# A change to a kernel

A Trainium2 kernel in Tile for eight cores. Each change is traced through the code before it is run; then its result is given, and at the end why.

## The inputs

From the reference program:

~~~python
D_MODEL = 1024
BATCH = 1
SEQ = 512
DEPTH = 2
CHUNK = 64
N_HEADS_M = 4
DH_M = 256
W_M = N_HEADS_M * DH_M
CONV_W = 4
N_HEADS_A = 8
DH_A = 128
W_A = N_HEADS_A * DH_A
N_HEADS_IDX = 8
DH_IDX = 64
IDX_W_SCALE = (N_HEADS_IDX ** -0.5) * (DH_IDX ** -0.5)
TOPK_MAX = 256
Q_BLOCK = 128
D_FF = 2816
ROPE_THETA = 10000.0
EPS = 1e-6
NEG = -1e30
FORGET_BIAS_LO = 3.0
FORGET_BIAS_HI = 6.0
SPLITS = (W_M, W_M, W_M, W_M, N_HEADS_M, N_HEADS_M, W_A, DH_A, DH_A,
          N_HEADS_IDX * DH_IDX, N_HEADS_IDX, DH_IDX, D_MODEL, D_MODEL)
N_IN = sum(SPLITS)
OFF_F = 4 * W_M + N_HEADS_M
kernel_name = 'hybrid_mlstm_dsa_sandwich_block'
_drawn_inputs = setup_float32
def setup_float32(seed: int = 0) -> dict:
    key = jax.random.key(0)
    ks = jax.random.split(key, 16)
    def nrm(k, shape, scale):
        return jax.random.normal(k, shape, jnp.float32) * scale
    def gain(k, shape):
        return 1.0 + 0.05 * jax.random.normal(k, shape, jnp.float32)
    b_in = nrm(ks[6], (DEPTH, N_IN), 0.02)
    b_in = b_in.at[:, OFF_F:OFF_F + N_HEADS_M].add(
        jnp.linspace(FORGET_BIAS_LO, FORGET_BIAS_HI, N_HEADS_M, dtype=jnp.float32))
    return {
        'x': nrm(ks[0], (BATCH, SEQ, D_MODEL), 1.0),
        'norm_mix_pre': gain(ks[1], (DEPTH, D_MODEL)),
        'norm_mix_post': gain(ks[2], (DEPTH, D_MODEL)),
        'norm_ffn_pre': gain(ks[3], (DEPTH, D_MODEL)),
        'norm_ffn_post': gain(ks[4], (DEPTH, D_MODEL)),
        'w_in': nrm(ks[5], (DEPTH, D_MODEL, N_IN), D_MODEL ** -0.5),
        'b_in': b_in,
        'conv_qk': nrm(ks[7], (DEPTH, CONV_W, 2 * W_M), CONV_W ** -0.5),
        'norm_mlstm_head': gain(ks[8], (DEPTH, W_M)),
        'norm_idx_k': gain(ks[9], (DEPTH, DH_IDX)),
        'w_branch_mlstm': nrm(ks[10], (DEPTH, W_M, D_MODEL), W_M ** -0.5),
        'w_branch_attn': nrm(ks[11], (DEPTH, W_A, D_MODEL), W_A ** -0.5),
        'w_out': nrm(ks[12], (DEPTH, D_MODEL, D_MODEL), D_MODEL ** -0.5),
        'w_ffn_gate': nrm(ks[13], (DEPTH, D_MODEL, D_FF), D_MODEL ** -0.5),
        'w_ffn_up': nrm(ks[14], (DEPTH, D_MODEL, D_FF), D_MODEL ** -0.5),
        'w_ffn_down': nrm(ks[15], (DEPTH, D_FF, D_MODEL), D_FF ** -0.5),
    }
def setup_float32(seed=0):
    import zlib
    import numpy as np
    out = dict(_drawn_inputs(seed))
    spreads = {}
    factors = {}
    for name, (base, spread) in spreads.items():
        noise = np.random.default_rng([zlib.crc32(name.encode()), seed]).standard_normal(out[name].shape)
        drawn = base * np.exp(spread * noise) if base else spread * noise
        out[name] = __import__('jax').numpy.asarray(drawn.astype(out[name].dtype))
    for name, factor in factors.items():
        out[name] = (out[name] * factor).astype(out[name].dtype)
    return out
def setup_inputs():
    return {k: jnp.asarray(v).astype(jnp.bfloat16) for k, v in setup_float32(0).items()}
~~~

## The kernel

This version passes the check below. Parts that the changes do not touch are left out, as marked.

~~~python
import contextlib
import math
import numpy as np
import ml_dtypes
import concourse.bass as bass
from concourse import mybir
from concourse.replica_groups import get_cc_xor_peer_info
BF = mybir.dt.bfloat16
F32 = mybir.dt.float32
ALU = mybir.AluOpType
ACTF = mybir.ActivationFunctionType
AX = mybir.AxisListType
G8 = [list(range(8))]
S = 512
DEPTH = 2
EPS = 1e-6
NEG = -1e30
OFF_MQ, OFF_MK, OFF_MV, OFF_MO = 0, 1024, 2048, 3072
OFF_IF = 4096
OFF_AQ = 4104
OFF_AK = 5128
OFF_GM = 5968
KVW = 840
IDX_W_SCALE = (8 ** -0.5) * (64 ** -0.5)
C8 = ("core_a", "core_b", "hbm")
CH = [q * 2 + j for j in range(2) for q in range(4)]
def input_shard_spec():
    return {
        "x": (None, C8, None),
        "w_ffn_gate": (None, None, C8),
        "w_ffn_up": (None, None, C8),
        "w_ffn_down": (None, C8, None),
    }
def _rope_table(dim):
    half = dim // 2
    inv = 10000.0 ** (-np.arange(half, dtype=np.float32) / np.float32(half))
    ang = np.arange(S, dtype=np.float32)[:, None] * inv[None, :].astype(np.float32)
    c, s = np.cos(ang).astype(np.float32), np.sin(ang).astype(np.float32)
    return np.concatenate([c, c], 1), np.concatenate([-s, s], 1)
def kernel(tc, ins, outs):
# ... lines 41 to 62 left out
    NB = bf_np.shape[1]
# ... lines 64 to 74 left out
    with (
# ... lines 76 to 78 left out
        tc.sbuf_pool(name="work", bufs=1) as tp,
        tc.psum_pool(name="ps", bufs=5) as pp,
        tc.psum_pool(name="pst", bufs=2) as pt,
        tc.psum_pool(name="psw", bufs=1) as pw,
    ):
        def psum(name, shape=(128, 512)):
            return pp.tile(list(shape), F32, name=name, tag="acc")
        def psum_t(shape, dt, name):
            return pt.tile(shape, dt, name=name, tag="tr")
        def f32w(name, shape=(128, 512)):
            return tp.tile(list(shape), F32, name=name, tag="f32w", bufs=4)
        tiles_of, dgs_of = {}, {}
        def small(name, shape, dt=F32, bufs=2):
            tiles_of[name] = t_ = tp.tile(list(shape), dt, name=name, tag=name, bufs=bufs)
            return t_
        def act_set(name):
            tc.keep_in_program_order(nc.scalar.preload_act_table_set(name))
        def warm(n, w=384):
            for _ in range(n):
                tc.keep_in_program_order(nc.tensor.matmul(idle[:, 0:w], lhsT=EYE, rhs=bc[:, 0:w], start=True, stop=True))
        EXP_SET = "exp_and_others"
        class InOrder:
            def __init__(self, eng):
                self.eng, self.last = eng, None
            def __getattr__(self, name):
                def issue(*a, **k):
                    with contextlib.ExitStack() as st:
                        if self.last is not None:
                            st.enter_context(tc.issue_after(self.last))
                        r = getattr(self.eng, name)(*a, **k)
                    self.last = r.ins
                    return r
                return issue
        pool, stream = InOrder(nc.gpsimd), InOrder(nc.sync)
        MANUAL = {mybir.EngineType.PE, mybir.EngineType.Activation, mybir.EngineType.DVE}
        LN_SET, RSQ_SET, SILU_SET = "natural_log_exp_and_others", "abs_reciprocal_sqrt_and_small", "silu_and_others"
        def exchange(dst, src, pattern, gather, stream):
            with tc.collective(replica_groups=G8, shared_outs=[dst], sems=1, stream=stream) as cc:
                (recv,) = cc.sems
                kw = dict(repeat=pattern) if gather else dict(rearrange=pattern)
                cc.remote_dma_broadcast_einops(dst, src, remote_sem=recv, **kw)
                cc.wait_inc(recv, 16, acquire=[dst])
        def pair_exchange(dst, src, stream):
            with tc.collective(replica_groups=G8, shared_outs=[dst], sems=1, stream=stream) as cc:
                (recv,) = cc.sems
                for arm in tc.SwitchCoreId([mybir.EngineType.Pool], n=128):
                    peer = get_cc_xor_peer_info(arm.logical, 1, node_id_4=arm.node_id_4)
                    cc.remote_dma(dst, src, remote_sem=recv, pid=peer.peer_pid, routing_id=peer.peer_routing_id, dma_engine_mask=peer.peer_dma_mask)
                cc.wait_inc(recv, 16, acquire=[dst])
        def load(dst, src):
            stream.dma_start(out=dst, in_=src)
        def load_cols(dst, src, step):
            for k in range(0, dst.shape[1], step):
                load(dst[:, k:k + step, :], src[:, k:k + step, :])
        x_in = tp.tile([64, 1024], BF, name="x_in", tag="f32w", bufs=4)
        load(x_in[:], ins["x"][0])
        bc = cp.tile([128, NB], BF, name="bc")
        blk = lambda i: bc[:, i * 128:(i + 1) * 128]
        EYE, ONES1024, ONES, ONES256, HEYE = (blk(i) for i in range(5))
        SEL = [blk(5), blk(6)]
        ROLL = blk(7)
        CAT, SAT = bc[:, 1024:1536], bc[:, 1536:2048]
        nc.scalar.dma_start(out=bc[:, 0:384], in_=bf_d[:, 0:384])
        idle = pw.tile([128, 512], F32, name="idle", tag="idle")
        grow = cp.tile([48, 128], BF, name="grow")
        rope = cp.tile([128, 384], F32, name="rope")
        CI, SI, CA, SA = rope[:, 0:64], rope[:, 64:128], rope[:, 128:256], rope[:, 256:384]
        nik_all = cp.tile([64, DEPTH, 64], BF, name="nik_all")
# ... lines 147 to 150 left out
        brow = cp.tile([1, DEPTH, KVW + 8], BF, name="brow")
        nc.scalar.dma_start(out=grow[0:16, :], in_=ins["norm_mix_pre"][:, :].rearrange("l (c p) -> (l c) p", p=128))
        fc = cp.tile([128, 576], F32, name="fc")
        gpost = cp.tile([128, DEPTH, 256], BF, name="gpost")
        TOKQ = fc[:, 448:576]
        EYEF, SELQ, TRIM, SWAP = fc[:, 0:128], fc[:, 128:192], fc[:, 192:320], fc[:, 320:448]
        NORMS = ("norm_mix_pre", "norm_ffn_pre", "norm_ffn_post")
        def indexer_weights(l):
            wl = ins["w_in"][l].rearrange("(k p) c -> p k c", p=128)
            w_kv = wp.tile([128, 8, KVW + 8], BF, name="w_kv")
            load_cols(w_kv[:, :, 256:KVW], wl[:, :, OFF_AK + 256:OFF_AK + KVW], 1)
            load(w_kv[:, :, KVW:KVW + 8], wl[:, :, OFF_IF:OFF_IF + 8])
            return w_kv
        w_kv0 = indexer_weights(0)
        load(brow[:, :, 0:KVW], ins["b_in"][:, OFF_AK:OFF_AK + KVW].unsqueeze(0))
        load(brow[:, :, KVW:KVW + 8], ins["b_in"][:, OFF_IF:OFF_IF + 8].unsqueeze(0))
        ones_row = bc[0:1, 256:384]
        sel = cp.tile([4, 129], F32, name="sel")
        adm = cp.tile([128, 256], F32, name="adm")
        selb = cp.tile([4, 128], BF, name="selb")
        kcs = cp.tile([64, DEPTH, 128], F32, name="kcs")
        NP = 30
        prow = cp.tile([32, 128], BF, name="prow")
        pcol = cp.tile([128, NP], F32, name="pcol")
        gcol = cp.tile([128, 48], F32, name="gcol")
        PR = {}
        epsc = cp.tile([128, 1], F32, name="epsc")
        nc.vector.memset(epsc[:], EPS)
        l16 = cp.tile([128, 1], F32, name="l16")
        nc.vector.memset(l16[:], math.log(16.0))
        leps = cp.tile([128, 1], F32, name="leps")
        nc.vector.memset(leps[:], math.log(EPS / 2))
        ones4 = cp.tile([4, 1], F32, name="ones4")
        nc.vector.memset(ones4[:], 1.0)
        def key_tables(l_, eng):
            n_ = nik_all[:, l_, :]
            eng.tensor_tensor(out=kcs[:, l_, 0:64], in0=CI[0:64], in1=n_, op=ALU.mult)
            eng.tensor_tensor(out=kcs[:, l_, 64:96], in0=SI[0:64, 0:32], in1=n_[:, 32:64], op=ALU.mult)
            eng.tensor_tensor(out=kcs[:, l_, 96:128], in0=SI[0:64, 32:64], in1=n_[:, 0:32], op=ALU.mult)
        pid = nc.sync.partition_id()
        def more_constants():
            load(fc[:, 0:192], f32_d[:, 0:192])
            load(rope[0:64, 128:384], rope_d[bass.ds(pid * 64, 64), 128:384])
# ... lines 194 to 225 left out
        def param_cols():
            ppr = psum_t([128, NP], BF, "ppr")
            nc.tensor.transpose(ppr[:], prow[0:NP, :], EYE[0:NP, 0:NP])
            nc.scalar.copy(out=pcol[:], in_=ppr[:])
        nmh = cp.tile([128, DEPTH], BF, name="nmh")
        gcol0 = cp.tile([128, 16], F32, name="gcol0")
        def gain_cols(dst, n, copy=nc.vector.tensor_copy):
            pg_ = psum_t([128, n], BF, "pgc")
            nc.tensor.transpose(pg_[:], grow[0:n, :], EYE[0:n, 0:n])
            copy(out=dst[:].rearrange("p (n j q) -> p n j q", j=2, q=4), in_=pg_[:].rearrange("p (n q j) -> p n j q", j=2, q=4))
        def gain(i, l):
            r = i * 16 + l * 8
            src = gcol0 if i == 0 else gcol
            return src[:, r:r + 8].unsqueeze(2).broadcast_to([128, 8, 32])
        def col(*key):
            return pcol[:, PR[key]:PR[key] + 1]
        xT = [ap.tile([128, 8, 32], F32, name=f"xT{hf}") for hf in range(2)]
        px = psum_t([128, 8, 64], BF, "px")
        for kk in range(8):
            nc.tensor.transpose(px[:, kk, :], x_in[:, CH[kk] * 128:(CH[kk] + 1) * 128], EYE[0:64, 0:64])
        for hf in range(2):
# ... lines 247 to 249 left out
        def square(src, hf):
            sq = small(f"sq{hf}", [128, 8, 32], BF, 1)
            nc.scalar.activation(out=sq[:], in_=src, func=ACTF.Square)
            return sq
        def inv_rms(sq, hf):
            pr = psum_t([128, 32], F32, "pr")
            for kk in range(8):
                nc.tensor.matmul(pr[:], lhsT=ONES1024, rhs=sq[:, kk, :], start=kk == 0, stop=kk == 7)
            rs = small(f"rs{hf}", [128, 32], F32, 1)
            nc.scalar.activation(out=rs[:], in_=pr[:], func=ACTF.Abs_reciprocal_sqrt, bias=epsc[:])
            return rs[:].unsqueeze(1).broadcast_to([128, 8, 32])
        def norm_in(zT, hf, g_post):
            sq = square(zT, hf)
            zg = small(f"zg{hf}", [128, 8, 32], F32, 1)
            nc.vector.tensor_tensor(out=zg[:], in0=zT, in1=g_post, op=ALU.mult)
            return zg, sq
        def norm_add(zg, sq, hf, dst):
            rs = inv_rms(sq, hf)
            nc.vector.tensor_tensor(out=zg[:], in0=zg[:], in1=rs, op=ALU.mult)
            nc.vector.tensor_tensor(out=dst, in0=xT[hf][:], in1=zg[:], op=ALU.add)
        def rope_apply(dst, src, Ct, St, n, d, P0, P1, name, eng=nc.vector):
            h = d // 2
            a = tp.tile([128, n, d], F32, name=f"ra{name}", tag=f"ra{n}_{d}")
            b = tp.tile([128, n, d], F32, name=f"rb{name}", tag=f"rb{n}_{d}")
            P = P1 - P0
            cb = Ct[P0:P1].unsqueeze(1).broadcast_to([P, n, d])
            eng.tensor_tensor(out=a[P0:P1], in0=src, in1=cb, op=ALU.mult)
            s1 = St[P0:P1, 0:h].unsqueeze(1).broadcast_to([P, n, h])
            s2 = St[P0:P1, h:d].unsqueeze(1).broadcast_to([P, n, h])
            eng.tensor_tensor(out=b[P0:P1, :, 0:h], in0=src[:, :, h:d], in1=s1, op=ALU.mult)
            eng.tensor_tensor(out=b[P0:P1, :, h:d], in0=src[:, :, 0:h], in1=s2, op=ALU.mult)
            eng.tensor_tensor(out=dst, in0=a[P0:P1], in1=b[P0:P1], op=ALU.add)
        hT = ap.tile([128, 8, 64], BF, name="hT")
        hTlo = ap.tile([128, 8, 64], BF, name="hTlo")
        def layer_pre(l, hf, h_all, zT_fn=None, g_post=None):
            hp_ = ap.tile([128, 8, 32], BF, name=f"hp{hf}")
# ... lines 286 to 306 left out
        def gathered(name):
            return ap.tile([128, 2, 8, 8, 32], BF, name=name, tag="h_all")
        act_set(RSQ_SET)
        h_all = gathered("h_all0")
        pre = [layer_pre(0, hf, h_all) for hf in range(2)]
        for hf in (0, 1, 0, 1):
            next(pre[hf], None)
        for l in range(DEPTH):
# ... lines 315 to 320 left out
            w_m = wp.tile([128, 8, 512], BF, name="w_m", tag="w_m")
            def load_m(i, o):
                load_cols(w_m[:, :, i * 128:(i + 1) * 128], wl[:, :, bass.ds(o + pid * 128, 128)], 2)
# ... lines 324 to 326 left out
            w_ag = wp.tile([128, 8, 384], BF, name="w_ag", tag="w_ag")
            w_aq, w_g = w_ag[:, :, 0:128], w_ag[:, :, 128:384]
            w_bm, w_ba, w_o = (wp.tile([128, 8, 1024], BF, name=n_) for n_ in ("w_bm", "w_ba", "w_o"))
            def load_square(w_, src):
                for k in range(8):
                    for c in range(2):
                        load(w_[:, k, c * 512:(c + 1) * 512], src[l, k * 128:(k + 1) * 128, c * 512:(c + 1) * 512])
            def load_early():
                load_m(1, OFF_MK)
                load_cols(w_aq, wl[:, :, bass.ds(OFF_AQ + pid * 128, 128)], 2)
            def load_late():
                if l == 0:
                    late_constants(1)
                load_m(2, OFF_MV)
                if l == 0:
                    late_constants(2)
                load_m(3, OFF_MO)
                for i in range(2):
                    load_cols(w_g[:, :, i * 128:(i + 1) * 128], wl[:, :, bass.ds(OFF_GM + i * 1024 + pid * 128, 128)], 2)
            def load_squares():
                load_square(w_ba, ins["w_branch_attn"])
                load_square(w_bm, ins["w_branch_mlstm"])
            def load_ffn():
                w_f2 = wp.tile([128, 8, 704], BF, name="w_f2", tag="w_m")
                w_fg, w_fu = w_f2[:, :, 0:352], w_f2[:, :, 352:704]
                load_cols(w_fg, ins["w_ffn_gate"][l].rearrange("(k p) c -> p k c", p=128), 1)
                load_cols(w_fu, ins["w_ffn_up"][l].rearrange("(k p) c -> p k c", p=128), 1)
                w_fd = wp.tile([128, 3, 1024], BF, name="w_fd", tag="w_ag")
                for kt in range(3):
                    r = 128 if kt < 2 else 96
                    for c in range(2):
                        load(w_fd[:r, kt, c * 512:(c + 1) * 512], ins["w_ffn_down"][l, kt * 128:kt * 128 + r, c * 512:(c + 1) * 512])
                return w_f2, w_fd
            if l > 0:
                load_squares()
                load_m(0, OFF_MQ)
                load_early()
            def own_mm(dst, w, c0, c1, n, idx=False):
                srcs = [hT] + ([hTlo] if (hp and idx) else [])
                for si, src in enumerate(srcs):
                    for kk in range(8):
                        for g, c in enumerate((c0, c1)):
                            nc.tensor.matmul(dst[g * 64:(g + 1) * 64], lhsT=src[:, kk, :], rhs=w[:, CH[kk], c:c + n], start=si == 0 and kk == 0, stop=False)
                for g, c in enumerate((c0, c1)):
                    nc.tensor.matmul(dst[g * 64:(g + 1) * 64], lhsT=ones_row[:, 0:64], rhs=brow[0:1, l, c:c + n], start=False, stop=True)
            def proj(name, w, c0, ps_=None, k0=0, k1=8):
                ps_ = ps_ or psum(name)
                for kk in range(k0, k1):
                    nc.tensor.matmul(ps_[:], lhsT=w[:, CH[kk], c0:c0 + 128], rhs=h_all[:, :, :, kk, :], start=kk == 0, stop=kk == 7)
                return ps_[:].rearrange("p (h r t) -> p h r t", h=2, t=32)
            def nat(t_):
                return t_.rearrange("p (r h t) -> p h r t", h=2, t=32)
            qkT = ap.tile([128, 2, 2, 512], BF, name="qkT", tag="qkT")
            pres = {}
            def conv_weights(l_, i):
                dg = small(f"dg{i}", [128, 4, 128], BF, 1)
                for j in range(4):
                    c_ = col(("cq", "ck")[i], l_, j)
                    if l_ == 0:
                        nc.scalar.activation(out=dg[:, j, :], in_=EYE, func=ACTF.Copy, scale=c_)
                    else:
                        pool.tensor_scalar_mul(out=dg[:, j, :], in0=EYE, scalar1=c_)
                dgs_of[l_, i] = dg
            def qk_evac(i, pq):
                pre = small("pre", [128, 516], BF)
                nc.gpsimd.memset(pre[:, 0:4], 0.0)
                nc.scalar.activation(out=nat(pre[:, 4:516]), in_=pq, func=ACTF.Identity, bias=col(("mq", "mk")[i], l, 0))
                pres[i] = pre
            def qk_conv(i):
                dg, pre = dgs_of[l, i], pres[i]
                pc = psum("pc")
                for j in range(4):
                    nc.tensor.matmul(pc[:], lhsT=dg[:, j, :], rhs=pre[:, 1 + j:513 + j], start=j == 0, stop=j == 3)
                nc.scalar.activation(out=qkT[:, 0, i, :], in_=pc[:], func=ACTF.Silu)
# ... lines 401 to 427 left out
            ki4 = tp.tile([64, 4, 64], BF, name="ki4")
# ... lines 429 to 440 left out
            NK = 2 if hp else 1
# ... lines 442 to 444 left out
            kip = tp.tile([128, 2, 64], BF, name="kip")
            nc.scalar.copy(out=kip[:, 0:NK], in_=ptk[:, 0:NK])
            kv_all = ap.tile([128, 4, 8, 64], BF, name="kv_all", tag="kv_all")
# ... lines 448 to 459 left out
            if hp:
                qir = tp.tile([128, 4, 64], F32, name="qir", tag="qir")
                rope_apply(qir[:], piq[:, 0:256].rearrange("p (n d) -> p n d", n=4), CI, SI, 4, 64, 0, 128, "qi")
                qi2 = tp.tile([128, 4, 2, 64], BF, name="qi2")
                nc.vector.tensor_copy(out=qi2[:, :, 0, :], in_=qir[:])
                nc.vector.tensor_tensor(out=qi2[:, :, 1, :], in0=qir[:], in1=qi2[:, :, 0, :], op=ALU.subtract)
            else:
                qi2 = tp.tile([128, 2, 2, 64], BF, name="qi2")
# ... lines 468 to 471 left out
            wsel = tp.tile([128, 4, 64], F32 if hp else BF, name="wsel")
# ... lines 473 to 479 left out
            if_all = ap.tile([4, 2, 8, 64], F32, name="if_all", tag="if_all")
            exchange(if_all[:], ifp[:], "R p j t -> S p j R t", True, "if")
            NQ = qi2.shape[1]
            qiT = tp.tile([128, 4, 128], BF, name="qiT")
            pqi = psum_t([128, 4, 128], BF, "pqi")
            for j in range(NQ):
                nc.tensor.transpose(pqi[:, j, :], qi2[:, j, :, :], EYE)
            nc.scalar.copy(out=qiT[:, 0:NQ], in_=pqi[:, 0:NQ])
            bo2 = small("bo2", [128, 5])
            def half_biases():
                pool.tensor_scalar_mul(out=bo2[:, 4:5], in0=col("aq", l, 0), scalar1=128 ** -0.5)
                pool.tensor_scalar_mul(out=bo2[:, 0:1], in0=col("mo", l, 0), scalar1=0.5)
                pool.tensor_scalar_mul(out=bo2[:, 2:3], in0=col("gm", l, 0), scalar1=0.5)
                pool.tensor_scalar_mul(out=bo2[:, 3:4], in0=col("ga", l, 0), scalar1=0.5)
            if l > 0:
                half_biases()
            def key_value():
                pkv = psum("pkv")
                own_mm(pkv[:, 0:128], w_kv, 0, 128, 128)
                return pkv
            def key_rope(pkv):
                kf = tp.tile([64, 128], F32, name="kf", tag="qir")
                nc.scalar.copy(out=kf[:], in_=pkv[0:64, 0:128])
                kv_tok = tp.tile([128, 128], BF, name="kv_tok")
                nc.scalar.copy(out=kv_tok[64:128, :], in_=pkv[64:128, 0:128])
                rope_apply(kv_tok[0:64, :].unsqueeze(1), kf[:].unsqueeze(1), CA, SA, 1, 128, 0, 64, "k", pool)
                return kv_tok
            if l > 0:
                kv_tok = key_value()
            if l == 0:
                kv_tok = key_rope(key_value())
            rowA = ap.tile([4, 2, 512], F32, name="rowA", tag="zp0")
            rowM = ap.tile([4, 512], F32, name="rowM", tag="em")
            rowC = ap.tile([4, 2, 512], BF, name="rowC")
            ir = if_all[:, 0, :, :].rearrange("p r t -> p (r t)")
            fr = if_all[:, 1, :, :].rearrange("p r t -> p (r t)")
            nc.vector.tensor_tensor_scan(out=rowA[:, 0, :], data0=ones4[:, 0:1].broadcast_to([4, 512]), data1=fr, initial=0.0, op0=ALU.mult, op1=ALU.add)
            nc.vector.tensor_tensor_scan(out=rowM[:], data0=fr, data1=ir, initial=0.0, op0=ALU.add, op1=ALU.max)
            def decay_rows():
                pool.tensor_tensor(out=rowC[:, 0, :], in0=rowM[:], in1=rowA[:, 0, :], op=ALU.subtract)
                pool.tensor_tensor(out=rowA[:, 1, :], in0=ir, in1=rowA[:, 0, :], op=ALU.subtract)
            def floor_rows():
                pool.tensor_tensor(out=rowM[:], in0=rowA[:, 0, :], in1=rowC[:, 0, :], op=ALU.add)
            kiA = ki_all[:, 0, :, :].rearrange("p r t -> p (r t)")
            kiB = ki_all[:, 1, :, :].rearrange("p r t -> p (r t)")
            psS = psum("psS")
            rls = []
            def head_sum(j):
                for kh in range(2):
                    nc.tensor.matmul(psS[kh * 64:(kh + 1) * 64, 0:256], lhsT=wsel[:, j, :], rhs=rls[j][:, kh * 256:(kh + 1) * 256], start=j == 0, stop=j == 3)
            for j in range(4):
                psc = psum("psc")
                if hp:
                    nc.tensor.matmul(psc[:], lhsT=qiT[:, j, :], rhs=kiA, start=True, stop=False)
                    nc.tensor.matmul(psc[:], lhsT=qiT[:, j, :], rhs=kiB, start=False, stop=True)
                else:
                    rr = slice((j % 2) * 64, (j % 2) * 64 + 64)
                    nc.tensor.matmul(psc[:], lhsT=qiT[rr, j // 2, :], rhs=kiA[rr], start=True, stop=True)
                rl = f32w("rl") if hp else tp.tile([128, 512], BF, name="rl", tag="f32w", bufs=4)
                nc.scalar.activation(out=rl[:], in_=psc[:], func=ACTF.Relu)
                rls.append(rl)
                if hp and j >= 2:
                    head_sum(j - 2)
            if hp:
                head_sum(2)
                head_sum(3)
            else:
                pkv = key_value()
                head_sum(0)
                head_sum(1)
                head_sum(2)
                head_sum(3)
                kv_tok = key_rope(pkv)
            act_set(SILU_SET)
            sc = ap.tile([128, 256], F32, name="sc")
            nc.vector.tensor_tensor(out=sc[:], in0=psS[:, 0:256], in1=adm[:], op=ALU.add)
            wk = ap.tile([128, 256], F32, name="wk")
            top = ap.tile([128, 128], F32, name="top")
# ... lines 558 to 563 left out
            if l == 0:
                param_cols()
                half_biases()
                pool.tensor_copy(out=selb[:], in_=sel[:, 0:128])
                conv_weights(0, 0)
            pq0 = proj("pq", w_m, 0)
            qk_evac(0, pq0)
            if l == 0:
                conv_weights(0, 1)
            decay_rows()
            pq1 = proj("pq", w_m, 128)
            qk_evac(1, pq1)
            kvp = tp.tile([128, 2, 64], BF, name="kvp")
            ptv = psum_t([128, 2, 64], BF, "ptv")
            nc.tensor.transpose(ptv[:], kv_tok[:], EYE)
            nc.scalar.copy(out=kvp[:], in_=ptv[:])
            exchange(kv_all[:, 0:2], kvp[:], "R p j t -> S p j R t", True, "kv")
            kT = kv_all[:, 0, :, :].rearrange("p r t -> p (r t)")
            pM = psum("pM")
            nc.tensor.matmul(pM[:], lhsT=selb[:], rhs=rowC[:, 0, :], start=True, stop=True)
            qk_conv(0)
            Mb = ap.tile([128, 512], F32, name="Mb", tag="Mb")
            nc.scalar.activation(out=Mb[:], in_=pM[:], func=ACTF.Identity, bias=l16[:])
            Md = ap.tile([128, 4, 128], F32, name="Md", tag="Md")
# ... lines 588 to 590 left out
            act_set(EXP_SET)
            paq = proj("paq", w_aq, 0)
            aqb = tp.tile([128, 512], BF, name="aqb", tag="aqb")
            nc.scalar.activation(out=nat(aqb[:]), in_=paq, func=ACTF.Identity, scale=128 ** -0.5, bias=bo2[:, 4:5])
            pa = psum_t([128, 4], F32, "pa")
            for t in range(4):
                nc.tensor.matmul(pa[:, t:t + 1], lhsT=rowA[:, 1, t * 128:(t + 1) * 128], rhs=sel[:, 128:129], start=True, stop=True)
            acol = small("acol", [128, 4])
            nc.scalar.copy(out=acol[:], in_=pa[:])
            prl = psum("prl")
            nc.tensor.matmul(prl[:], lhsT=ROLL, rhs=aqb[:], start=True, stop=True)
            aq1 = tp.tile([128, 512], BF, name="aq1", tag="aq1")
            pool.tensor_tensor(out=aq1[:], in0=aqb[:], in1=CAT, op=ALU.mult)
            aq2 = tp.tile([128, 512], BF, name="aq2")
            nc.scalar.copy(out=aq2[:], in_=prl[:])
            pool.tensor_tensor(out=aq2[:], in0=aq2[:], in1=SAT, op=ALU.mult)
            qa = ap.tile([128, 8, 64], BF, name="qa")
            pool.tensor_tensor(out=qa[:].rearrange("p s t -> p (s t)"), in0=aq1[:], in1=aq2[:], op=ALU.add)
            q_all = ap.tile([128, 8, 64], BF, name="q_all")
# ... lines 610 to 613 left out
            def ml_decay(st):
                W = 512 - st * 128
                dw = f32w("dw")
                nc.scalar.activation(out=dw[:, 0:128], in_=Md[:, st, :], func=ACTF.Exp, scale=-1.0, bias=acol[:, st:st + 1])
                if W > 128:
                    nc.scalar.activation(out=dw[:, 128:W], in_=Mb[:, st * 128 + 128:512], func=ACTF.Exp, scale=-1.0, bias=acol[:, st:st + 1])
                dws[st] = dw
            def ml_score(st):
                W = 512 - st * 128
                pS = psum("pS")
                for d in range(2):
                    nc.tensor.matmul(pS[:, 0:W], lhsT=qkT[:, d, 1, st * 128:(st + 1) * 128], rhs=qkT[:, d, 0, st * 128:512], start=d == 0, stop=d == 1)
                sb = small("sb", [128, 512], BF)
                nc.scalar.copy(out=sb[:, 0:W], in_=pS[:, 0:W])
                sT = small("sT", [128, 512], BF, 4)
                pool.tensor_tensor(out=sT[:, 0:W], in0=sb[:, 0:W], in1=dws[st][:, 0:W], op=ALU.mult)
                sTs[st] = sT
            acc = {}
            def ml_sum(st):
                W = 512 - st * 128
                if st == 0:
                    acc["n"], acc["d"] = psum("pn"), psum("pd")
                sT = sTs[st]
                nc.tensor.matmul(acc["n"][:, st * 128:512], lhsT=vt[:, st, :], rhs=sT[:, 0:W], start=st == 0, stop=st == 3)
                nc.tensor.matmul(acc["d"][:, st * 128:512], lhsT=ONES, rhs=sT[:, 0:W], start=st == 0, stop=st == 3)
            vA = ap.tile([128, 4, 128], BF, name="vA")
            def attn_v():
                pva = psum_t([128, 4, 128], BF, "pva")
                for j in range(4):
                    nc.tensor.transpose(pva[:, j, :], kv_all[:, 1, 2 * j:2 * j + 2, :], EYE)
                return pva
            def den_floor():
                pem = psum("pem")
                nc.tensor.matmul(pem[:], lhsT=selb[:], rhs=rowC[:, 1, :], start=True, stop=True)
                return pem
            gps = {}
            def gate_mm(i, w_, c0, k0, k1):
                if k0 == 0:
                    gps[i] = psum("pg")
                for kk in range(k0, k1):
                    nc.tensor.matmul(gps[i][:], lhsT=w_[:, CH[kk], c0:c0 + 128], rhs=h_all[:, :, :, kk, :], start=kk == 0, stop=kk == 7)
            def gate_src(i):
                return gps[i][:].rearrange("p (h r t) -> p h r t", h=2, t=32)
            ml_decay(0)
            ml_decay(1)
            gate_mm("o", w_m, 384, 0, 4)
            vf = tp.tile([128, 512], BF, name="vf", tag="vf")
            nc.scalar.activation(out=nat(vf[:]), in_=pvf, func=ACTF.Identity, bias=col("mv", l, 0))
            ml_decay(2)
            ml_decay(3)
            pvt = psum_t([128, 4, 128], BF, "pvt")
            for t in range(4):
                nc.tensor.transpose(pvt[:, t, :], vf[:, t * 128:(t + 1) * 128], EYE)
            vt = ap.tile([128, 4, 128], BF, name="vt")
            nc.scalar.copy(out=vt[:], in_=pvt[:])
            ml_score(0)
            psw = psum_t([128, 128], F32, "psw")
            nc.tensor.matmul(psw[:], lhsT=SWAP, rhs=top[:], start=True, stop=True)
            mm2 = tp.tile([128, 128], F32, name="mm2")
            nc.vector.scalar_tensor_tensor(out=mm2[:], in0=psw[:], scalar=-1e29, in1=top[:, ::-1], op0=ALU.max, op1=ALU.max)
            thr = small("thr", [128, 1])
            nc.vector.tensor_reduce(out=thr[:], in_=mm2[:], axis=AX.X, op=ALU.min)
            mb = ap.tile([128, 256], BF, name="mb")
            nc.vector.tensor_scalar(out=mb[:], in0=sc[:], scalar1=thr[:], scalar2=NEG, op0=ALU.is_lt, op1=ALU.mult)
            for st in range(1, 4):
                ml_score(st)
            pva = attn_v()
            nc.vector.tensor_copy(out=vA[:], in_=pva[:])
            nc.scalar.activation(out=rowC[:, 1, :], in_=rowM[:], func=ACTF.Exp, scale=-2.0, bias=leps[0:4])
            PT = [ap.tile([128, 4, 2, 128], BF, name=f"PT{a}") for a in range(2)]
            haT = [ap.tile([128, 4, 64], BF, name=f"haT{a}") for a in range(2)]
            pls, pes = {}, {}
            def attn_logits(g):
                pl = psum("pl")
                for kh in range(2):
                    c = slice(kh * 256, (kh + 1) * 256)
                    nc.tensor.matmul(pl[:, c], lhsT=q_all[:, 2 * g:2 * g + 2, :], rhs=kT[:, c], start=True, stop=False)
                    nc.tensor.matmul(pl[:, c], lhsT=SEL[kh], rhs=mb[:], start=False, stop=True)
                pls[g] = pl
            def attn_exp(g):
                pl = pls[g]
                nb = small("nb", [128, 1], F32, 4)
                nc.vector.tensor_reduce(out=nb[:], in_=pl[:], axis=AX.X, op=ALU.max, negate=True)
                pe = small("pe", [128, 512], BF, 4)
                sm = small("sm", [128, 1], F32, 4)
                nc.scalar.activation(out=pe[:], in_=pl[:], func=ACTF.Exp, bias=nb[:], accum_out=sm[:])
                pes[g] = (pe, sm)
            def attn_scale(g):
                pe, sm = pes[g]
                ri = small("ri", [128, 1])
                nc.vector.reciprocal(out=ri[:], in_=sm[:])
                nc.vector.tensor_scalar_mul(out=pe[:], in0=pe[:], scalar1=ri[:])
            def attn_transpose(g):
                t_ = psum_t([128, 4, 128], BF, "PTp")
                for s_ in range(4):
                    nc.tensor.transpose(t_[:, s_, :], pes[g][0][:, s_ * 128:(s_ + 1) * 128], EYE)
                nc.vector.tensor_copy(out=PT[g // 2][:, :, g % 2, :], in_=t_[:])
            def attn_pv(a):
                pho = psum("pho")
                for st in range(4):
                    nc.tensor.matmul(pho[:, 0:256], lhsT=vA[:, st, :], rhs=PT[a][:, st, :, :], start=st == 0, stop=st == 3)
                nc.vector.tensor_copy(out=haT[a][:].rearrange("p k t -> p (k t)"), in_=pho[:, 0:256])
            gp = ap.tile([128, 8, 2, 64], BF, name="gp")
            def gate_act(i):
                gth = f32w("gth")
                nc.scalar.activation(out=nat(gth[:]), in_=gate_src(i), func=ACTF.Tanh, scale=0.5, bias=bo2[:, 2 + i:3 + i])
                pool.tensor_scalar(out=gp[:, :, i, :], in0=gth[:].rearrange("p (s t) -> p s t", s=8), scalar1=0.5, scalar2=0.5, op0=ALU.mult, op1=ALU.add)
            pool.tensor_scalar_mul(out=bo2[:, 1:2], in0=nmh[:, l:l + 1], scalar1=0.5)
            for g in range(4):
                attn_logits(g)
            gate_mm("o", w_m, 384, 4, 8)
            attn_exp(0)
            attn_exp(1)
            attn_exp(2)
            attn_scale(0)
            attn_exp(3)
            og = ap.tile([128, 512], F32, name="og")
            nc.scalar.activation(out=nat(og[:]), in_=gate_src("o"), func=ACTF.Tanh, scale=0.5, bias=bo2[:, 0:1])
            pool.tensor_scalar(out=og[:], in0=og[:], scalar1=1.0, scalar2=bo2[:, 1:2], op0=ALU.add, op1=ALU.mult)
            for st in range(4):
                ml_sum(st)
            pn, pd = acc["n"], acc["d"]
            attn_scale(1)
            attn_transpose(0)
            un = tp.tile([128, 512], BF, name="un", tag="vf")
            nc.scalar.copy(out=un[:], in_=pn[:])
            usp = ap.tile([128, 8, 2, 64], BF, name="usp", tag="aq2")
            pool.tensor_tensor(out=usp[:, :, 0, :], in0=og[:].rearrange("p (r t) -> p r t", t=64), in1=un[:].rearrange("p (r t) -> p r t", t=64), op=ALU.mult)
            p2 = f32w("p2")
            nc.scalar.activation(out=p2[:], in_=pd[:], func=ACTF.Square, scale=math.sqrt(EPS / 2))
            attn_scale(2)
            attn_transpose(1)
            pem = den_floor()
            d2 = tp.tile([128, 512], BF, name="d2", tag="aqb")
            nc.vector.tensor_tensor(out=d2[:], in0=p2[:], in1=pem[:], op=ALU.max)
            sqn = tp.tile([128, 512], BF, name="sqn", tag="aq1")
            nc.scalar.activation(out=sqn[:], in_=pn[:], func=ACTF.Square)
            gate_mm(0, w_g, 0, 0, 4)
            attn_scale(3)
            attn_transpose(2)
            attn_transpose(3)
            pq2 = psum("pq2")
            nc.tensor.matmul(pq2[:], lhsT=ONES256, rhs=sqn[:], start=True, stop=False)
            nc.tensor.matmul(pq2[:], lhsT=EYE, rhs=d2[:], start=False, stop=True)
            nc.scalar.copy(out=usp[:, :, 1, :], in_=pq2[:].rearrange("p (r t) -> p r t", t=64))
            us_all = ap.tile([128, 8, 2, 64], BF, name="us_all")
            exchange(us_all[:], usp[:], "R p S e t -> S p R e t", False, "u")
            gate_mm(0, w_g, 0, 4, 8)
            gate_act(0)
            gate_mm(1, w_g, 128, 0, 8)
            gate_act(1)
            attn_pv(0)
            attn_pv(1)
            g_all = ap.tile([128, 8, 2, 64], BF, name="g_all")
            exchange(g_all[:], gp[:], "R p S g t -> S p R g t", False, "g")
            act_set(RSQ_SET)
            if l == 0:
                key_tables(1, pool)
                gain_cols(gcol, 48, nc.scalar.copy)
            def quarter_mm(pb, w_, src, k0=0, k1=8):
                for k in range(k0, k1):
                    lhs, row = src(k)
                    for q in range(4):
                        nc.tensor.matmul(pb[q * 32:(q + 1) * 32, 0:256], lhsT=lhs, rhs=w_[:, row, q * 256:(q + 1) * 256], start=k == 0, stop=k == 7, tile_position=(0, q * 32))
                return pb
            gv = g_all[:].rearrange("p (q j) g t -> p g j q t", j=2)
            yT = [ap.tile([128, 8, 32], BF, name=f"yT{hf}") for hf in range(2)]
            pbs = {}
            def branch_mm(hf, bi, k0=0, k1=8):
                ts = slice(hf * 32, (hf + 1) * 32)
                if k0 == 0:
                    pbs[hf, bi] = psum("pb")
                if bi == 0:
                    quarter_mm(pbs[hf, bi], w_bm, lambda k: (um[hf][:, k // 2, k % 2, :], k), k0, k1)
                else:
                    quarter_mm(pbs[hf, bi], w_ba, lambda k: (haT[k // 4][:, k % 4, ts], k), k0, k1)
# ... lines 790 to 806 left out
            def mixer_out(hf):
# ... lines 808 to 831 left out
                fp = ap.tile([128, 8, 32], BF, name=f"fp{hf}")
# ... lines 833 to 837 left out
            tot = tp.tile([128, 4, 64], F32, name="tot")
            nc.vector.tensor_tensor(out=tot[:], in0=sv[:, :, 0, :], in1=sv[:, :, 1, :], op=ALU.add)
            nc.scalar.activation(out=tot[:], in_=tot[:], func=ACTF.Abs_reciprocal_sqrt)
            um = [ap.tile([128, 4, 2, 32], BF, name=f"um{hf}") for hf in range(2)]
# ... lines 842 to 864 left out
            gT = [ap.tile([128, 3, 256], BF, name=f"gT{hf}", tag=("Mb", "Md")[hf]) for hf in range(2)]
            def ffn_up(hf):
                def up_mm(ps, c0, m, p0, t0, tn):
                    for kk in range(8):
                        nc.tensor.matmul(ps[p0:p0 + m, 0:tn], lhsT=w_f2[:, CH[kk], c0:c0 + m], rhs=f_all[:, hf, t0 // 32:(t0 + tn) // 32, kk, :], start=kk == 0, stop=kk == 7, tile_position=(0, p0))
                def glu(ps_g, ps_u, pg, pu, m, po, ft, t0, tn):
                    sg = f32w("sg", (128, 256))
                    nc.scalar.activation(out=sg[po:po + m, 0:tn], in_=ps_g[pg:pg + m, 0:tn], func=ACTF.Silu)
                    nc.vector.tensor_tensor(out=gT[hf][po:po + m, ft, t0:t0 + tn], in0=sg[po:po + m, 0:tn], in1=ps_u[pu:pu + m, 0:tn], op=ALU.mult)
# ... lines 874 to 890 left out
            z_alls = [ap.tile([128, 8, 8, 32], BF, name=f"z_all{hf}", tag=("qkT" if hf == 0 else "kv_all")) for hf in range(2)]
            def ffn_down(hf):
                zp = ap.tile([128, 8, 8, 32], BF, name=f"zp{hf}", tag=f"zp{hf}")
# ... lines 894 to 913 left out
            def ffn_zT(hf):
                warm(2 + hf)
                pz2 = psum("pz2")
                for r in range(8):
                    nc.tensor.matmul(pz2[:, 0:256], lhsT=HEYE, rhs=z_alls[hf][:, r, :, :], start=r == 0, stop=r == 7)
                return pz2[:, 0:256].rearrange("p (k t) -> p k t", t=32)
# ... lines 920 to 933 left out
            else:
# ... lines 935 to 938 left out
                for hf in range(2):
                    zg, sq = zsq[hf]
                    xb = tp.tile([128, 8, 32], BF, name=f"xb{hf}", tag=f"xg{hf}")
# ... lines 942 to 949 left out
                    x_all = ap.tile([128, 8, 256], BF, name=f"x_all{hf}", tag=f"zp{hf}")
# ... lines 951 to 956 left out
~~~

## The check

Each version is built for the chip and then run in the instruction-level simulator with its race detector on. The run must end, and the outputs must be finite and agree with the reference within bounds. A version can fail by a data race, a semaphore race, a deadlock, NaN or inf, wrong values, a read of memory that it has not written, or a refusal by the build. The simulator fills memory that was never written with NaN and refuses most reads of bytes that still belong to an earlier tile. Tile gives a tile its slot at its first write; tiles of one tag take their slots in the order in which the code first writes them, while other ready work may be reordered; a deadlock over slots is found when the kernel is built.

## Change 1, to the kernel above

~~~diff
--- before.py
+++ after.py
@@ -86,7 +86,7 @@
         def psum_t(shape, dt, name):
             return pt.tile(shape, dt, name=name, tag="tr")
         def f32w(name, shape=(128, 512)):
-            return tp.tile(list(shape), F32, name=name, tag="f32w", bufs=4)
+            return tp.tile(list(shape), F32, name=name, tag="f32w", bufs=5)
         tiles_of, dgs_of = {}, {}
         def small(name, shape, dt=F32, bufs=2):
             tiles_of[name] = t_ = tp.tile(list(shape), dt, name=name, tag=name, bufs=bufs)
@@ -130,7 +130,7 @@
         def load_cols(dst, src, step):
             for k in range(0, dst.shape[1], step):
                 load(dst[:, k:k + step, :], src[:, k:k + step, :])
-        x_in = tp.tile([64, 1024], BF, name="x_in", tag="f32w", bufs=4)
+        x_in = tp.tile([64, 1024], BF, name="x_in", tag="f32w", bufs=5)
         load(x_in[:], ins["x"][0])
         bc = cp.tile([128, NB], BF, name="bc")
         blk = lambda i: bc[:, i * 128:(i + 1) * 128]
@@ -168,6 +168,8 @@
         sel = cp.tile([4, 129], F32, name="sel")
         adm = cp.tile([128, 256], F32, name="adm")
         selb = cp.tile([4, 128], BF, name="selb")
+        selc = cp.tile([36, 1], BF, name="selc")
+        rowB = cp.tile([36, 512], BF, name="rowB")
         kcs = cp.tile([64, DEPTH, 128], F32, name="kcs")
         NP = 30
         prow = cp.tile([32, 128], BF, name="prow")
@@ -374,6 +376,11 @@
                 for kk in range(k0, k1):
                     nc.tensor.matmul(ps_[:], lhsT=w[:, CH[kk], c0:c0 + 128], rhs=h_all[:, :, :, kk, :], start=kk == 0, stop=kk == 7)
                 return ps_[:].rearrange("p (h r t) -> p h r t", h=2, t=32)
+            def proj_part(ps_, w, c0, hf, k0=0, k1=8):
+                for kk in range(k0, k1):
+                    nc.tensor.matmul(ps_[:, hf * 256:(hf + 1) * 256], lhsT=w[:, CH[kk], c0:c0 + 128], rhs=h_all[:, hf, :, kk, :], start=kk == 0, stop=kk == 7)
+            def tokens(ps_):
+                return ps_[:].rearrange("p (h r t) -> p h r t", h=2, t=32)
             def nat(t_):
                 return t_.rearrange("p (r h t) -> p h r t", h=2, t=32)
             qkT = ap.tile([128, 2, 2, 512], BF, name="qkT", tag="qkT")
@@ -481,10 +488,15 @@
             exchange(if_all[:], ifp[:], "R p j t -> S p j R t", True, "if")
             NQ = qi2.shape[1]
             qiT = tp.tile([128, 4, 128], BF, name="qiT")
+            if l > 0:
+                pqs = [psum("pq") for _ in range(2)]
+                proj_part(pqs[0], w_m, 0, 0)
             pqi = psum_t([128, 4, 128], BF, "pqi")
             for j in range(NQ):
                 nc.tensor.transpose(pqi[:, j, :], qi2[:, j, :, :], EYE)
             nc.scalar.copy(out=qiT[:, 0:NQ], in_=pqi[:, 0:NQ])
+            if l > 0:
+                proj_part(pqs[1], w_m, 128, 0, 0, 4)
             bo2 = small("bo2", [128, 5])
             def half_biases():
                 pool.tensor_scalar_mul(out=bo2[:, 4:5], in0=col("aq", l, 0), scalar1=128 ** -0.5)
@@ -504,12 +516,10 @@
                 nc.scalar.copy(out=kv_tok[64:128, :], in_=pkv[64:128, 0:128])
                 rope_apply(kv_tok[0:64, :].unsqueeze(1), kf[:].unsqueeze(1), CA, SA, 1, 128, 0, 64, "k", pool)
                 return kv_tok
-            if l > 0:
-                kv_tok = key_value()
             if l == 0:
                 kv_tok = key_rope(key_value())
             rowA = ap.tile([4, 2, 512], F32, name="rowA", tag="zp0")
-            rowM = ap.tile([4, 512], F32, name="rowM", tag="em")
+            rowM = ap.tile([4, 512], F32, name="rowM", tag="Mb")
             rowC = ap.tile([4, 2, 512], BF, name="rowC")
             ir = if_all[:, 0, :, :].rearrange("p r t -> p (r t)")
             fr = if_all[:, 1, :, :].rearrange("p r t -> p (r t)")
@@ -518,8 +528,10 @@
             def decay_rows():
                 pool.tensor_tensor(out=rowC[:, 0, :], in0=rowM[:], in1=rowA[:, 0, :], op=ALU.subtract)
                 pool.tensor_tensor(out=rowA[:, 1, :], in0=ir, in1=rowA[:, 0, :], op=ALU.subtract)
+                pool.tensor_copy(out=rowB[0:4, :], in_=rowA[:, 1, :])
+                pool.tensor_tensor(out=rowB[32:36, :], in0=rowA[:, 1, :], in1=rowB[0:4, :], op=ALU.subtract)
             def floor_rows():
-                pool.tensor_tensor(out=rowM[:], in0=rowA[:, 0, :], in1=rowC[:, 0, :], op=ALU.add)
+                pool.tensor_tensor(out=rowA[:, 1, :], in0=rowA[:, 0, :], in1=rowC[:, 0, :], op=ALU.add)
             kiA = ki_all[:, 0, :, :].rearrange("p r t -> p (r t)")
             kiB = ki_all[:, 1, :, :].rearrange("p r t -> p (r t)")
             psS = psum("psS")
@@ -535,7 +547,7 @@
                 else:
                     rr = slice((j % 2) * 64, (j % 2) * 64 + 64)
                     nc.tensor.matmul(psc[:], lhsT=qiT[rr, j // 2, :], rhs=kiA[rr], start=True, stop=True)
-                rl = f32w("rl") if hp else tp.tile([128, 512], BF, name="rl", tag="f32w", bufs=4)
+                rl = f32w("rl") if hp else tp.tile([128, 512], BF, name="rl", tag="f32w", bufs=5)
                 nc.scalar.activation(out=rl[:], in_=psc[:], func=ACTF.Relu)
                 rls.append(rl)
                 if hp and j >= 2:
@@ -547,7 +559,9 @@
                 pkv = key_value()
                 head_sum(0)
                 head_sum(1)
+                proj_part(pqs[1], w_m, 128, 0, 4, 6)
                 head_sum(2)
+                proj_part(pqs[1], w_m, 128, 0, 6, 8)
                 head_sum(3)
                 kv_tok = key_rope(pkv)
             act_set(SILU_SET)
@@ -565,13 +579,24 @@
                 param_cols()
                 half_biases()
                 pool.tensor_copy(out=selb[:], in_=sel[:, 0:128])
+                pool.memset(selc[:], 0.0)
+                pool.memset(rowB[:], 0.0)
+                for p in (0, 32):
+                    pool.tensor_copy(out=selc[p:p + 4, :], in_=sel[:, 128:129])
                 conv_weights(0, 0)
-            pq0 = proj("pq", w_m, 0)
+                pq0 = proj("pq", w_m, 0)
+            else:
+                proj_part(pqs[0], w_m, 0, 1)
+                pq0 = tokens(pqs[0])
             qk_evac(0, pq0)
             if l == 0:
                 conv_weights(0, 1)
             decay_rows()
-            pq1 = proj("pq", w_m, 128)
+            if l == 0:
+                pq1 = proj("pq", w_m, 128)
+            else:
+                proj_part(pqs[1], w_m, 128, 1)
+                pq1 = tokens(pqs[1])
             qk_evac(1, pq1)
             kvp = tp.tile([128, 2, 64], BF, name="kvp")
             ptv = psum_t([128, 2, 64], BF, "ptv")
@@ -594,7 +619,7 @@
             nc.scalar.activation(out=nat(aqb[:]), in_=paq, func=ACTF.Identity, scale=128 ** -0.5, bias=bo2[:, 4:5])
             pa = psum_t([128, 4], F32, "pa")
             for t in range(4):
-                nc.tensor.matmul(pa[:, t:t + 1], lhsT=rowA[:, 1, t * 128:(t + 1) * 128], rhs=sel[:, 128:129], start=True, stop=True)
+                nc.tensor.matmul(pa[:, t:t + 1], lhsT=rowB[:, t * 128:(t + 1) * 128], rhs=selc[:], start=True, stop=True)
             acol = small("acol", [128, 4])
             nc.scalar.copy(out=acol[:], in_=pa[:])
             prl = psum("prl")
@@ -654,9 +679,19 @@
                     nc.tensor.matmul(gps[i][:], lhsT=w_[:, CH[kk], c0:c0 + 128], rhs=h_all[:, :, :, kk, :], start=kk == 0, stop=kk == 7)
             def gate_src(i):
                 return gps[i][:].rearrange("p (h r t) -> p h r t", h=2, t=32)
+            gp = ap.tile([128, 8, 2, 64], BF, name="gp")
+            def gate_act(i):
+                gth = f32w("gth")
+                nc.scalar.activation(out=nat(gth[:]), in_=gate_src(i), func=ACTF.Tanh, scale=0.5, bias=bo2[:, 2 + i:3 + i])
+                pool.tensor_scalar(out=gp[:, :, i, :], in0=gth[:].rearrange("p (s t) -> p s t", s=8), scalar1=0.5, scalar2=0.5, op0=ALU.mult, op1=ALU.add)
+            og = ap.tile([128, 512], F32, name="og")
+            def output_gate():
+                nc.scalar.activation(out=nat(og[:]), in_=gate_src("o"), func=ACTF.Tanh, scale=0.5, bias=bo2[:, 0:1])
+                pool.tensor_scalar(out=og[:], in0=og[:], scalar1=1.0, scalar2=bo2[:, 1:2], op0=ALU.add, op1=ALU.mult)
+            pool.tensor_scalar_mul(out=bo2[:, 1:2], in0=nmh[:, l:l + 1], scalar1=0.5)
             ml_decay(0)
             ml_decay(1)
-            gate_mm("o", w_m, 384, 0, 4)
+            gate_mm("o", w_m, 384, 0, 8)
             vf = tp.tile([128, 512], BF, name="vf", tag="vf")
             nc.scalar.activation(out=nat(vf[:]), in_=pvf, func=ACTF.Identity, bias=col("mv", l, 0))
             ml_decay(2)
@@ -665,7 +700,12 @@
             for t in range(4):
                 nc.tensor.transpose(pvt[:, t, :], vf[:, t * 128:(t + 1) * 128], EYE)
             vt = ap.tile([128, 4, 128], BF, name="vt")
+            if l > 0:
+                output_gate()
             nc.scalar.copy(out=vt[:], in_=pvt[:])
+            if l > 0:
+                gate_mm(0, w_g, 0, 0, 8)
+                gate_act(0)
             ml_score(0)
             psw = psum_t([128, 128], F32, "psw")
             nc.tensor.matmul(psw[:], lhsT=SWAP, rhs=top[:], start=True, stop=True)
@@ -679,7 +719,7 @@
                 ml_score(st)
             pva = attn_v()
             nc.vector.tensor_copy(out=vA[:], in_=pva[:])
-            nc.scalar.activation(out=rowC[:, 1, :], in_=rowM[:], func=ACTF.Exp, scale=-2.0, bias=leps[0:4])
+            nc.scalar.activation(out=rowC[:, 1, :], in_=rowA[:, 1, :], func=ACTF.Exp, scale=-2.0, bias=leps[0:4])
             PT = [ap.tile([128, 4, 2, 128], BF, name=f"PT{a}") for a in range(2)]
             haT = [ap.tile([128, 4, 64], BF, name=f"haT{a}") for a in range(2)]
             pls, pes = {}, {}
@@ -713,23 +753,15 @@
                 for st in range(4):
                     nc.tensor.matmul(pho[:, 0:256], lhsT=vA[:, st, :], rhs=PT[a][:, st, :, :], start=st == 0, stop=st == 3)
                 nc.vector.tensor_copy(out=haT[a][:].rearrange("p k t -> p (k t)"), in_=pho[:, 0:256])
-            gp = ap.tile([128, 8, 2, 64], BF, name="gp")
-            def gate_act(i):
-                gth = f32w("gth")
-                nc.scalar.activation(out=nat(gth[:]), in_=gate_src(i), func=ACTF.Tanh, scale=0.5, bias=bo2[:, 2 + i:3 + i])
-                pool.tensor_scalar(out=gp[:, :, i, :], in0=gth[:].rearrange("p (s t) -> p s t", s=8), scalar1=0.5, scalar2=0.5, op0=ALU.mult, op1=ALU.add)
-            pool.tensor_scalar_mul(out=bo2[:, 1:2], in0=nmh[:, l:l + 1], scalar1=0.5)
             for g in range(4):
                 attn_logits(g)
-            gate_mm("o", w_m, 384, 4, 8)
             attn_exp(0)
             attn_exp(1)
             attn_exp(2)
             attn_scale(0)
             attn_exp(3)
-            og = ap.tile([128, 512], F32, name="og")
-            nc.scalar.activation(out=nat(og[:]), in_=gate_src("o"), func=ACTF.Tanh, scale=0.5, bias=bo2[:, 0:1])
-            pool.tensor_scalar(out=og[:], in0=og[:], scalar1=1.0, scalar2=bo2[:, 1:2], op0=ALU.add, op1=ALU.mult)
+            if l == 0:
+                output_gate()
             for st in range(4):
                 ml_sum(st)
             pn, pd = acc["n"], acc["d"]
@@ -748,7 +780,10 @@
             nc.vector.tensor_tensor(out=d2[:], in0=p2[:], in1=pem[:], op=ALU.max)
             sqn = tp.tile([128, 512], BF, name="sqn", tag="aq1")
             nc.scalar.activation(out=sqn[:], in_=pn[:], func=ACTF.Square)
-            gate_mm(0, w_g, 0, 0, 4)
+            if l == 0:
+                gate_mm(0, w_g, 0, 0, 4)
+            else:
+                gate_mm(1, w_g, 128, 0, 4)
             attn_scale(3)
             attn_transpose(2)
             attn_transpose(3)
@@ -758,9 +793,12 @@
             nc.scalar.copy(out=usp[:, :, 1, :], in_=pq2[:].rearrange("p (r t) -> p r t", t=64))
             us_all = ap.tile([128, 8, 2, 64], BF, name="us_all")
             exchange(us_all[:], usp[:], "R p S e t -> S p R e t", False, "u")
-            gate_mm(0, w_g, 0, 4, 8)
-            gate_act(0)
-            gate_mm(1, w_g, 128, 0, 8)
+            if l == 0:
+                gate_mm(0, w_g, 0, 4, 8)
+                gate_act(0)
+                gate_mm(1, w_g, 128, 0, 8)
+            else:
+                gate_mm(1, w_g, 128, 4, 8)
             gate_act(1)
             attn_pv(0)
             attn_pv(1)
~~~

### Trace

1. The hunks, in order.
 - `f32w`, `x_in` and `rl`: tag "f32w" goes from 4 to 5 slots of 2048 B.
 - New constants `selc` [36,1] BF and `rowB` [36,512] BF.
 - `proj_part`/`tokens`: half-bank projections of 256 columns.
 - l>0: two `pqs` tiles (tag "acc"), filled in pieces around `pqi`.
 - l>0: the early `kv_tok = key_value()` goes.
 - `rowM` moves from tag "em" to "Mb".
 - `decay_rows` also writes `rowB`; `floor_rows` writes `rowA[:, 1]`.
 - `pqs[1]` pieces go between the `head_sum` calls.
 - l==0 fills `selc` and zeroes `rowB`; pq0/pq1 are completed by half.
 - `pa` uses `rowB` and `selc`.
 - `gp`, `gate_act`, `og`, `output_gate` and the `bo2[:, 1:2]` write move up; gate "o" runs 0..8 at once.
 - l>0: output gate and gate 0 run before `ml_score(0)`, and gate 1 is split 0..4, 4..8.
 - The Exp for `rowC[:, 1]` reads `rowA[:, 1]`.

2. Space. "f32w" adds 2048 B, `rowB` 1024 B and `selc` one small padded unit; "em" gives back 2048 B if only `rowM` used it. Growth is small and the total cannot be formed from the printed lines.

3. `proj_part` shapes. `h_all[:, hf, :, kk, :]` is [128,8,32], 256 columns, written to `ps_[:, hf*256:...]`. The old full call read (h, r, t), so half h sits at column h*256 + r*32 + t. `tokens` uses the same rearrange. The layouts agree.

4. Accumulation bits: does the second half's `start` destroy the first? The Trainium skill's PSUM page states that `first_mm` clears the bits of the whole 2 KiB bank, not the data. For `pqs[0]`, hf=0 runs kk 0..7, ending before hf=1 kk=0. For `pqs[1]`, hf=0 runs 0..3, then 4..5, then 6..7, and hf=1 starts only at the later `proj_part(pqs[1], w_m, 128, 1)`. The foreign matmuls between them go to other tiles, so other banks. No matmul accumulates onto half 0 after half 1's start. With PE keeping written order, the sums are whole; `stop` is reached in both halves.

5. "acc" slots, five, layer 1. `hp` is set in unprinted lines; since `pqs` exists only for l>0 and is used in its else branch, layer 1 takes that branch (layer 0 must take the other). First writes: pqs0, pqs1, psc0, psc1, psc2 fill five. psc3 takes psc0's slot after relu 0, `pkv` takes psc1's, `psS` (first written at `head_sum(0)`) takes psc2's. Each needs only an earlier Relu on ScalarE. At the end pqs0, pqs1, pkv and psS are live with one free. `qk_evac` empties the pq tiles and `key_rope` empties pkv before `pM` and `pc` follow. No cycle.

6. Inputs of the early projection. `load_m(0, OFF_MQ)` and `load_early()` for l>0 stand at the layer's head, so columns 0:256 of `w_m` are written. `h_all` of layer 1 is written in partly unprinted lines (`layer_pre`); the printed lines between the new place and the old hold no write of it. Lines 558 to 563, unprinted, lie in between; nothing printed suggests that they fill it.

7. The removed `key_value()`. Its result was overwritten by `kv_tok = key_rope(pkv)` before any read. The second call stays in the else branch, so no needed value goes.

8. `rowM` on "Mb". Does anything read it after `Mb` takes the slot? The printed accesses after the scan were those of `decay_rows`, `floor_rows` (a write) and the Exp. The last two now use `rowA`. `decay_rows` precedes `pM`, and `Mb` is evacuated from `pM`, which needs `rowC[:, 0]`. The slot goes rowM, Mb, gT0, then layer 1's rowM once `gT0`'s readers end. Closed by `pool.tensor_tensor(out=rowA[:, 1, :], in0=rowA[:, 0, :], in1=rowC[:, 0, :], ...)`.

9. Does `floor_rows` overwrite `rowA[:, 1]` too early? Its call is unprinted, but it reads `rowC[:, 0]`, produced by `decay_rows`, whose `rowB` operations consume `rowA[:, 1]` within the same function. `pa` reads `rowB`, not `rowA`. Tile tracks the write after read on the Pool. The Exp then gets A + C, the same value as before. Tag "zp0" is next written after that Exp.

10. `rowB` contents. Rows 0:4 hold bf16(a), rows 32:36 hold a minus that, rows 4:32 are zero from `pool.memset(rowB[:], 0.0)`. This memset is traced at l==0 before `decay_rows()`, so it cannot erase data. Layer 1 rewrites only the eight live rows; the rest keep zero. `selc` is zeroed over 36 rows, then rows 0:4 and 32:36 receive the selector. All 36 contracted rows are initialised, so no NaN enters.

11. Numbers in `pa`. The sum is (hi+lo) times the selector column, into fp32 PSUM. The column selects a head, as `selb` does, taken as 0/1; its load is unprinted. Two bf16 parts keep about 16 bits: for |a| near 30 the error is near 3e-4, small in an exponent. Shapes: lhsT [36,128], rhs [36,1], output [128,1], both operands BF.

12. Is the Pool's shift from partition 0 to 32 legal? Both inputs of the subtract start at partition 0, only the output starts at 32, and every operand is in SBUF. The GPSIMD page speaks of each core working on its own 16 partitions; the Trainium skill does not say whether an ordinary Pool operation may write at another start partition. Same-engine dependence: that page warns that consecutive Pool instructions are no barrier between cores. memset, copy and subtract share tracked tiles, so Tile puts the waits; `issue_after` alone would not suffice. This remains a point of uncertainty, with no printed rule broken.

13. "f32w" in layer 1: dw0, dw1, dw2, dw3, then `gth`, all written before `ml_score(0)` frees dw0. With four slots, ScalarE would wait for a release behind PE and Pool work: `gth` needs dw0's release by sT(0), and that Pool multiply, queued behind `gp`'s operation, would wait for `gth`, a cycle. `bufs=5` gives `gth` its own slot; the four `rl` were read by `head_sum` earlier. Closed.

14. Early gates. `load_late` loads `load_m(2)`, `load_m(3)` and `w_g` in one function; `pvf` already needs part 2 of `w_m` before this place, so its trace is earlier and `w_g` is written. `bo2` columns 0, 2 and 3 come from `half_biases`; column 1 is written just before. `nmh`'s load is unprinted, and the move crosses no load. Tanh belongs to the exp set, active after `act_set(EXP_SET)`.

15. "acc" later. Layer 0: pg "o" plus four `pl` make five; `pn` and `pd` take the slots freed by `attn_exp(0)` and `attn_exp(1)`, and `output_gate()` empties pg. Layer 1: pg "o" and pg 0 are emptied before the logits. Then pn, pd, pem, pg 1 and pq2 make five at most. `gate_mm(1)` covers kk 0..3 and 4..7, start and stop once each, and `gate_act(1)` is common. Layer 1 ran `gate_act(0)` already, so both halves of `gp` are written before exchange "g".

16. Weighing. The order of accumulation, the slots, the reused "Mb" slot and the zero rows all close. The riskiest new access is the Pool write to `rowB[32:36]`; its data are covered by the whole-tile memset and the tracked `rowB[0:4]`, while its legality rests on no contrary rule. Next comes an unprinted reader of `rowM`. Neither gives a shown fault, so the forecast is a pass.

Verdict before the run: it passes the check (chance of passing: 83 in 100).

### Result

The version passed the check.

## Why change 1 passed

A near version deadlocked:

~~~text
concourse.bass_interp.DeadlockException: Deadlock detected!
Tile f_all_2636 (needed by I-2940, InstRemoteDMABroadcastHostgenTriggerAnt from kernel.py::116) is waiting for a slot of tag 'h_all' of pool 'act' (bufs=1); all of that tag's slots are held by h_all1_1741.
Tile gth_2447 (needed by I-2448, InstActivation from kernel.py::685) is waiting for a slot of tag 'f32w' of pool 'work' (bufs=4); all of that tag's slots are held by dw_2407, dw_2410, dw_2424, dw_2427.
Tile w_fd_2969 (needed by I-2970, InstDMACopy from kernel.py::108) is waiting for a slot of tag 'w_ag' of pool 'w' (bufs=1); all of that tag's slots are held by w_ag_1866.
[cut]
~~~

From that version to this one (the hunks that bear on the fault; 3 others are left out):

~~~diff
--- before.py
+++ after.py
@@ -87,5 +87,5 @@
             return pt.tile(shape, dt, name=name, tag="tr")
         def f32w(name, shape=(128, 512)):
-            return tp.tile(list(shape), F32, name=name, tag="f32w", bufs=4)
+            return tp.tile(list(shape), F32, name=name, tag="f32w", bufs=5)
         tiles_of, dgs_of = {}, {}
         def small(name, shape, dt=F32, bufs=2):
@@ -131,5 +131,5 @@
             for k in range(0, dst.shape[1], step):
                 load(dst[:, k:k + step, :], src[:, k:k + step, :])
-        x_in = tp.tile([64, 1024], BF, name="x_in", tag="f32w", bufs=4)
+        x_in = tp.tile([64, 1024], BF, name="x_in", tag="f32w", bufs=5)
         load(x_in[:], ins["x"][0])
         bc = cp.tile([128, NB], BF, name="bc")
@@ -548,5 +548,5 @@
                     rr = slice((j % 2) * 64, (j % 2) * 64 + 64)
                     nc.tensor.matmul(psc[:], lhsT=qiT[rr, j // 2, :], rhs=kiA[rr], start=True, stop=True)
-                rl = f32w("rl") if hp else tp.tile([128, 512], BF, name="rl", tag="f32w", bufs=4)
+                rl = f32w("rl") if hp else tp.tile([128, 512], BF, name="rl", tag="f32w", bufs=5)
                 nc.scalar.activation(out=rl[:], in_=psc[:], func=ACTF.Relu)
                 rls.append(rl)
~~~

The place most open to failure is layer 1, where `gate_act(0)` now stands between the four `ml_decay` calls and `ml_score(0)`. `dw` for 0 to 3 takes four "f32w" slots of 512 × 4 = 2048 B per partition, and `gth` is the next tile of that tag.

The first `dw` is freed only by the Pool multiply in `ml_score(0)` that writes `sT`. The `pool` wrapper issues that multiply after the one that fills `gp`, and the `gp` operation reads `gth`. With four slots the circle closes: `gth` waits for `dw`, `dw` for the `sT` multiply, that multiply for the `gp` operation, and this for `gth`.

The near run, with `bufs=4`, names this: `gth_2447`, needed by the activation I-2448, waits while `dw_2407`, `dw_2410`, `dw_2424` and `dw_2427` hold all slots. The waits of `f_all_2636` and `w_fd_2969` are likely consequences, since both come later in the layer.

`bufs=5` in `f32w`, repeated for `x_in` and `rl`, gives `gth` the fifth slot. Its activation runs, the Pool reaches the `sT` multiply, and the slots turn over. In the passing kernel before the change, `gate_act` came after every `ml_score`, so four sufficed.

The deciding rule is slot release after the last reader combined with Pool issue order; it comes from the code and the message.

The trace in hindsight. The forecast was right. Step 13 decided it: it derived the cycle that the near run reports and closed it with `bufs=5`.

One number is false. Step 11 says "for |a| near 30 the error is near 3e-4"; bf16 spacing there is 0.125, so the remainder is at most 0.0625 and its rounding error at most about 1.2e-4. The conclusion stands.

Steps 6, 8, 9, 11 and 14 touch left-out lines: the fill of `h_all`, the call of `floor_rows`, the loads of `sel` and `nmh`. The pass settles the second doubt of step 16 and, for the builder and simulator, the write to `rowB[32:36]` in step 12. Its timing against the memset on a chip was not run.

To carry over. When a tile's first write moves ahead of the work that frees older tiles of its tag, count the live tiles at that point. Then follow the freeing instruction back through its engine's forced issue order, to see whether it waits for the new tile.
